# A change to a kernel

A Trainium2 kernel in Tile. Each change is traced through the code before it is run; then its result is given, and at the end why.

## The inputs

From the reference program:

~~~python
D_MODEL = 1024
BATCH = 1
SEQ = 1024
DEPTH = 1
NSA_HEADS = 8
NSA_KV_GROUPS = 2
NSA_HEAD_DIM = 64
CMP_BLOCK = 32
CMP_STRIDE = 16
CMP_HIDDEN = 128
SEL_BLOCK = 64
SEL_TOPK = 8
WINDOW = 512
Q_BLOCK = 128
GLA_HEADS = 4
GLA_DK = 64
GLA_DV = 128
GLA_CHUNK = 64
GLA_LOWRANK = 16
GLA_TAU = 16.0
D_FF = 2816
EPS = 1e-6
NEG_INF = -1e30
FORCE = 1e9
NSA_Q_W = NSA_HEADS * NSA_HEAD_DIM
NSA_KV_W = NSA_KV_GROUPS * NSA_HEAD_DIM
GLA_K_W = GLA_HEADS * GLA_DK
GLA_V_W = GLA_HEADS * GLA_DV
D_MIX = NSA_Q_W + GLA_V_W
IN_SPLITS = (NSA_Q_W, NSA_KV_W, NSA_KV_W, NSA_KV_W, NSA_KV_W, NSA_KV_W, NSA_KV_W, NSA_HEADS * 3, GLA_K_W, GLA_K_W, GLA_V_W, GLA_V_W, GLA_LOWRANK)
D_IN_PROJ = sum(IN_SPLITS)
kernel_name = 'nsa_gla_macaron_hybrid'
_drawn_inputs = setup_inputs
def setup_inputs(seed: int = 0) -> dict:
    key = jax.random.key(seed)
    ks = jax.random.split(key, 24)
    f32 = jnp.float32
    def nrm(k, shape, scale):
        return jax.random.normal(k, shape, f32) * scale
    def gain(k, n):
        return 1.0 + 0.02 * jax.random.normal(k, (DEPTH, n), f32)
    L = DEPTH
    return {
        'x': nrm(ks[0], (BATCH, SEQ, D_MODEL), 1.0),
        'ffn1_norm': gain(ks[1], D_MODEL),
        'ffn1_w_gate': nrm(ks[2], (L, D_MODEL, D_FF), D_MODEL ** -0.5),
        'ffn1_w_up': nrm(ks[3], (L, D_MODEL, D_FF), D_MODEL ** -0.5),
        'ffn1_w_down': nrm(ks[4], (L, D_FF, D_MODEL), D_FF ** -0.5),
        'mix_norm': gain(ks[5], D_MODEL),
        'w_in': nrm(ks[6], (L, D_MODEL, D_IN_PROJ), D_MODEL ** -0.5),
        'nsa_pe_k': nrm(ks[7], (L, CMP_BLOCK, NSA_HEAD_DIM), 0.02),
        'nsa_w1_k': nrm(ks[8], (L, CMP_BLOCK * NSA_HEAD_DIM, CMP_HIDDEN), (CMP_BLOCK * NSA_HEAD_DIM) ** -0.5),
        'nsa_w2_k': nrm(ks[9], (L, CMP_HIDDEN, NSA_HEAD_DIM), CMP_HIDDEN ** -0.5),
        'nsa_pe_v': nrm(ks[10], (L, CMP_BLOCK, NSA_HEAD_DIM), 0.02),
        'nsa_w1_v': nrm(ks[11], (L, CMP_BLOCK * NSA_HEAD_DIM, CMP_HIDDEN), (CMP_BLOCK * NSA_HEAD_DIM) ** -0.5),
        'nsa_w2_v': nrm(ks[12], (L, CMP_HIDDEN, NSA_HEAD_DIM), CMP_HIDDEN ** -0.5),
        'gla_w_a2': nrm(ks[13], (L, GLA_LOWRANK, GLA_K_W), GLA_LOWRANK ** -0.5),
        'gla_b_a': nrm(ks[14], (L, GLA_K_W), 0.1),
        'gla_norm': gain(ks[15], GLA_DV),
        'w_out': nrm(ks[16], (L, D_MIX, D_MODEL), D_MIX ** -0.5),
        'ffn2_norm': gain(ks[17], D_MODEL),
        'ffn2_w_gate': nrm(ks[18], (L, D_MODEL, D_FF), D_MODEL ** -0.5),
        'ffn2_w_up': nrm(ks[19], (L, D_MODEL, D_FF), D_MODEL ** -0.5),
        'ffn2_w_down': nrm(ks[20], (L, D_FF, D_MODEL), D_FF ** -0.5),
        'final_norm': 1.0 + 0.02 * jax.random.normal(ks[21], (D_MODEL,), f32),
    }
def setup_inputs(seed=0):
    import zlib
    import numpy as np
    out = dict(_drawn_inputs(seed))
    spreads = {}
    factors = {'ffn1_norm': 5.148,
     'mix_norm': 3.223,
     'nsa_pe_k': 200.0,
     'nsa_pe_v': 200.0,
     'gla_b_a': 3.404,
     'gla_norm': 21.069,
     'ffn2_norm': 29.276,
     'final_norm': 20.714}
    for name, (base, spread) in spreads.items():
        noise = np.random.default_rng([zlib.crc32(name.encode()), seed]).standard_normal(out[name].shape)
        drawn = base * np.exp(spread * noise) if base else spread * noise
        out[name] = __import__('jax').numpy.asarray(drawn.astype(out[name].dtype))
    for name, factor in factors.items():
        out[name] = (out[name] * factor).astype(out[name].dtype)
    return out
~~~

## The kernel

This version passes the check below. Parts that the changes do not touch are left out, as marked.

~~~python
from contextlib import ExitStack
import concourse.bass as bass
import concourse.tile as tile
from concourse import mybir
F32 = mybir.dt.float32
R32 = mybir.dt.float32r
BF = mybir.dt.bfloat16
I32 = mybir.dt.int32
AF = mybir.ActivationFunctionType
OP = mybir.AluOpType
AX = mybir.AxisListType
PSUM = bass.MemoryType.PSUM
D = 1024
T = 1024
KT = 8
FT = 22
EPS = 1e-6
# ... lines 18 to 24 stand in the diff
EQ = ((0, 0), (0, 1), (1, 0), (2, 0), (1, 1))
PRE, APART, DELAY, QUAD, LA, LB, LC, LD, SD, SE, AHEAD, QM, PA, PB, Y1, Y2, TB, CD, CE, CF, YY, WF, NY = 2, 8, 8, 2, 1, 2, 2, 3, 0, 2, 3, 0, 6, 6, 4, 1, 3, 0, 0, 0, 8, 5, 0
PLAN = {0: "l", 1: "l", 2: "l", 3: "l", 4: "l", 5: "l", 6: "l", 7: "l", 14: "0s", 15: "s", 16: "0s", 17: "s", 18: "s",
        19: "0s", 20: "0s", 21: "s", 22: "x", 30: "1", 31: "1", 32: "1", 33: "1", 34: "y"}
LOOK = 4
AHEAD2 = 12
class Layer:
    def __init__(self, ctx, tc, ins, out, dbg):
        self.ctx, self.tc, self.nc = ctx, tc, tc.nc
        self.ins, self.out, self.dbg = ins, out, dbg
        nc = self.nc
        pool = lambda name, bufs=1, **kw: ctx.enter_context(tc.tile_pool(name=name, bufs=bufs, **kw))
        self.const = pool("const")
        self.ident = self.const.tile([128, 128], F32, name="ident")
        self.ones = self.const.tile([128, 1], F32, name="ones")
        self.gains = self.const.tile([128, 4, KT], F32, name="gains")
        self.mhalf = self.const.tile([128, 4], F32, name="mhalf")
        self.small = pool("small", 2)
        self.nt = pool("nt", 2)
        self.raw = pool("raw", 3)
        self.ps = pool("ps", 1, space=PSUM)
        self.pp = None
        self.dram = pool("dram", 1, space=bass.MemoryType.DRAM)
        self.ring = [None] * 6
        self.vacant, self.home, self.stacks = [], {}, []
        self.nbank = self.reserve = 0
        self.side, self.owed, self.turn = [], 0, False
        ctx.enter_context(tc.manual_schedule())
    def tick(self, n=1):
        for _ in range(n):
            self.settle()
            if self.owed and (self.turn or not self.side):
                self.owed -= 1
                self.fetch()
                self.turn = False
            elif self.side:
                self.turn = True
                try:
                    next(self.side[0])
                except StopIteration:
                    self.side.pop(0)
    def drain(self):
        while self.side:
            self.tick()
    def later(self, n):
        self.owed += n
    def weight(self, i):
        while self.wnext <= i:
            self.owed -= 1
            self.fetch()
        if any(w is self.wtile[i] for w, _ in self.wrest):
            self.settle()
        return self.wtile[i]
    def load_consts(self):
        nc = self.nc
        nc.vector.memset(self.mhalf, -0.5)
        nc.gpsimd.dma_start(self.ident, self.ins["c_ident"])
    def round_consts(self):
        for n in ("qx", "bias"):
            src = self.ins[f"c_{n}"]
            t = self.dram.tile(list(src.shape), R32, name=n)
            self.nc.gpsimd.dma_start(t, src)
            setattr(self, n, t)
    def open_slots(self, n, kind, side="left"):
        stack = ExitStack()
        new = []
        for i in range(n):
            pool = stack.enter_context(self.tc.tile_pool(name=f"{kind}{len(self.stacks)}_{i}", bufs=1, side=side))
            new.append((pool, kind))
        self.stacks.append((stack, new))
        self.vacant += new
    def close_slots(self):
        stack, old = self.stacks.pop()
        for s in old:
            self.vacant.remove(s)
        stack.close()
    def room(self, kinds):
        return sum(s[1] in kinds for s in self.vacant)
    def take(self, kinds, name, dt=R32, shape=(128, 2, 512)):
        for k in kinds:
# ... lines 105 to 111 left out
    def free(self, *tiles):
        for t in tiles:
            self.vacant.append(self.home.pop(id(t))[1])
    def home_of(self, t):
        return self.home.get(id(t))
    def pairs(self, j):
        if self.ring[j] is None:
            self.ring[j] = []
            for _ in range(2):
                s = next(s for s in self.vacant if s[1] == self.ringkind)
# ... lines 122 to 128 left out
    def open_banks(self, pairs):
        if self.pp:
            self.pp[0].close()
        stack = ExitStack()
        self.pp = stack, stack.enter_context(self.tc.tile_pool(name="pp" + "12"[pairs], bufs=1, space=PSUM))
    def pair(self):
        return self.pp[1].tile([128, 2, 512], F32, name="pair", tag="s", bufs=2)
    def one_bank(self, i):
        return (self.ps if i < 4 else self.pp[1]).tile([128, 512], F32, name="bank", tag=f"b{i}")
# ... lines 138 to 145 left out
        mm(ps, w[0], x[0], start=first, stop=False, skip_group_check=True)
        mm(ps, w[0], x[1], start=False, stop=False, skip_group_check=True)
        mm(ps, w[1], x[0], start=False, stop=last, skip_group_check=True)
# ... lines 149 to 156 left out
    def fetch(self, n=1):
        for _ in range(n):
# ... lines 159 to 177 left out
    def squares(self, st, x, ts, k, eng, first="acc"):
# ... lines 179 to 182 left out
        elif n == 1 and first == "acc":
            sq = self.nt.tile([128, 512], F32, name="acc", bufs=1)
# ... lines 185 to 188 left out
        st.setdefault("sums", []).append(sq)
        if len(st["sums"]) > 2:
            acc, prev, _ = st["sums"]
# ... lines 192 to 218 left out
    def norm(self, st, x, h, which, half, bank=3, inplace=False, wait=0, pace=1):
# ... lines 220 to 222 left out
        for _ in range(1 + wait):
# ... lines 224 to 226 left out
    def normed(self, rb, x, h, which, half, inplace=False, pace=1):
# ... lines 228 to 230 left out
        for k in range(KT + 2):
            if k > 1:
                lows.pop(0)()
# ... lines 234 to 238 left out
            for _ in range(int((k + 1) * pace) - int(k * pace)):
# ... lines 240 to 249 left out
    def combine(self, x, B, std, pace=1):
# ... lines 251 to 254 left out
        def step(n=1):
            clock[0] += n * pace
            while clock[0] >= 1:
# ... lines 258 to 267 left out
        for name, k0, ts in (("T2", 4, hi), ("T3", 0, hi), ("T1", 0, lo), ("T4", 4, lo)):
            while self.room("TA") < (5 if self.pos[0] >= 8 * std - 2 else 9):
                self.reserve = 4 * (self.pos[0] >= 8 * std)
                if lows:
                    lows.pop(0)()
                yield
            self.reserve = 0
            t = [self.take("TA", name) for _ in range(4)]
            for k in range(4):
# ... lines 277 to 279 left out
                if len(lows) == 2:
                    lows.pop(0)()
# ... lines 282 to 284 left out
        while lows:
            lows.pop(0)()
            yield from step()
    def ffn(self, w, B, rb, std, late, load, raws, hooks):
        nc = self.nc
        S, V, G, W, X, Y, Z, Q, L = [], {}, [], {}, {}, {}, {}, {}, {}
# ... lines 291 to 295 left out
        def stock():
            if not S:
                S.extend(self.take("TA", "S", F32) for _ in range(2))
            return S
        def sums(f, what):
            g, u = raws[f]
            a11, a12, a21, a22 = g[:, :512], g[:, 512:], u[:, :512], u[:, 512:]
            if what:
                V[f] = [self.take("RTA", "v", F32) for _ in range(2)]
# ... lines 305 to 313 left out
        def ready(f, q, kinds):
# ... lines 315 to 319 left out
            t = W[f, q] = self.take(kinds, "wt")
            nc.scalar.activation(t[:, 0], a, AF.Copy)
            def low():
# ... lines 323 to 325 left out
                if q == "A22":
                    self.free(raws.pop(f)[1])
# ... lines 328 to 334 left out
        def product(f, q, b, bank, first, last, post=None, keep=False):
            def mm():
                for _ in range(999):
# ... lines 338 to 346 left out
                if not keep:
                    self.free(W.pop((f, q)))
            seq.append(((f, q), lambda kinds: ready(f, q, kinds), mm, post))
        def extra():
            if not G:
                G.extend(self.take("TA", "g", F32) for _ in range(2))
# ... lines 353 to 357 left out
        def sums2(f, t0, t1):
# ... lines 359 to 366 left out
            k, l = f - HK, L.pop(f)
# ... lines 368 to 374 left out
        def partner(f):
            if HK <= f < FT:
                L[f] = self.take("RTA", "l", F32)
                send(L[f], tb[f - HK])
        def plain(f, half):
            def gate():
                z, u = Q.pop((f, half))
                scale = None if half else rb()
                t0 = L[f][:, 0] if half else extra()[1][:, f % 2]
                t = self.nt.tile([128, 512], F32, name="acc", bufs=1) if half else t0
# ... lines 385 to 392 left out
                if half:
                    sums2(f, t0, t)
                    self.free(L.pop(f))
                else:
                    send(bd[1][f], t)
            def bank(m):
                if (f, half) not in Q:
                    Q[f, half] = banks2()
                if half and m and f not in L:
                    L[f] = self.take("TA", "l", F32)
                    send(L[f][:, 0], bd[1][f])
                return Q[f, half][m]
            kind = "u" if "u11" in B and not half else ""
            for m in range(2):
                for i in range(2):
                    product(f, f"A{m + 1}{i + 1}", f"{kind}{i + 1}{half + 1}", lambda m=m: bank(m), i == 0, i == 1,
# ... lines 409 to 411 left out
        def strassen(f):
# ... lines 413 to 421 left out
            def p1():
                st["a"] = self.nt.tile([128, 512], F32, name="hf")
                snap(st["a"], X[f])
            def p2():
                a = st["a"]
                t = st["t"] = extra()[1][:, f % 2]
                nc.vector.tensor_tensor(a, Z.pop(f), a, OP.add)
# ... lines 429 to 435 left out
            def p3():
                z = X.pop(f)
                t = st["t1"] = self.nt.tile([128, 512], F32, name="acc", bufs=1)
# ... lines 439 to 443 left out
            def p4():
                t = st["t"]
                nc.vector.tensor_tensor(G[0][:, 0], Y.pop(f), G[0][:, 0], OP.add)
# ... lines 447 to 449 left out
            return {1: lambda: product(f, "A11", "11", pair, True, True, p1),
# ... lines 451 to 473 left out
        def stream(room, n=99):
            while loads and n and self.room("TA") > room and (len(have) < AHEAD2 or not room):
                key, srcs = loads.pop(0)
                t = have[key] = self.take("TA", "in", F32)
# ... lines 478 to 480 left out
        def need(key):
            while key not in have and loads:
                stream(0, 1)
            return have[key]
        def used(key):
            uses[key] -= 1
            if not uses[key]:
                self.free(have.pop(key))
        a2, b2, s2 = {}, {}, {}
        def hi_lo(src, kinds, name):
            t = self.take(kinds, name)
            nc.scalar.activation(t[:, 0], src, AF.Copy)
            return t, lambda: minus(t[:, 1], src, t[:, 0].bitcast(F32))
        def ready2(q, k, kinds):
# ... lines 495 to 502 left out
            if q == 6:
                r, a22 = need(("R", k)), need((("w", 6), j))[:, i]
                if j not in s2:
                    s2[j] = self.take("TA", "s2", F32)
# ... lines 507 to 533 left out
        def second(q, k):
# ... lines 535 to 546 left out
            def done(ks):
                for k in ks:
                    self.free(a2.pop((q, k)), b2.pop((q, k)))
# ... lines 550 to 555 left out
            def whole():
# ... lines 557 to 559 left out
                done((k,))
# ... lines 561 to 566 left out
            if k == HK - 1:
# ... lines 568 to 571 left out
                seq.append((("3", 4), None, lambda: done(last), None))
# ... lines 573 to 629 left out
        def go():
            for i, (key, _, mm, post) in enumerate(seq):
                while at_[0] < len(seq) and at_[0] <= i + LOOK and step(i):
# ... lines 633 to 642 left out
                if key[0] == FT - 1 and key[1] in gone:
                    self.free(*B.pop(gone[key[1]]))
# ... lines 645 to 707 left out
    def gla(self, h, qk, la, gv, wr, og_dram, one, work):
# ... lines 709 to 728 left out
        def decay2(i, b):
            ts = slice(i * 128, i * 128 + 128)
            eb = work.tile([128, 2, 128], F32, name="eb", bufs=3)
            nc.scalar.activation(eb, b, AF.Exp)
            ki = work.tile([128, 2, 128], F32, name="ki")
            nc.scalar.activation(ki, b, AF.Exp, scale=-1.0)
            bl = work.tile([128, 4, 1], F32, name="bl")
            b4 = b.rearrange("p a (c t) -> p (a c) t", c=2)
            nc.vector.tensor_copy(bl, b4[:, :, 63:64])
            es = work.tile([128, 4, 64], F32, name="es")
# ... lines 739 to 756 left out
        def scores2(i, A, kp):
            am = A_sb[i % 2]
            nc.vector.copy_predicated(am, amask[:, None, None, :].to_broadcast([128, 2, 2, 128]), A)
            kt = work.tile([128, 2, 128], F32, name="kt")
# ... lines 761 to 781 left out
        def finish(i, o, sg):
            og = self.nt.tile([128, 512], F32, name="acc", bufs=1).rearrange("p (h t) -> p h t", h=4)
            for j in range(2):
                nc.scalar.activation(og.rearrange("p (r j) t -> p j r t", j=2)[:, j], o[j], AF.Square)
            ss = work.tile([128, 4], F32, name="ss")
# ... lines 787 to 794 left out
        def out(i, og, parts):
            n = 4 // len(parts)
            ot = work.tile([128, 2, 512], R32, name="ot", bufs=1)
# ... lines 798 to 821 left out
        for i in range(8):
# ... lines 823 to 845 left out
            sg = work.tile([128, 4, 128], F32, name="sg", bufs=1)
# ... lines 847 to 859 left out
    def compress(self, X, Kc, Vc, one):
# ... lines 861 to 863 left out
        W = []
# ... lines 865 to 870 left out
        def product(b):
            w1, _, pe = W[b]
            m = one.tile([128, 16, 128], F32, name="m", bufs=1)
# ... lines 874 to 964 left out
    def compressed(self, b, Q, masks, scr, small, bank, out, pcd, seld):
# ... lines 966 to 1000 left out
            t = scr[:, 512:768].rearrange("p (r g n) -> p r g n", r=2, g=2)
            pr = p.rearrange("p (r g) n -> p r g n", g=2)
            nc.gpsimd.tensor_tensor(t, pr[:, :2], pr[:, 2:], OP.add)
            ip = scr[:, 768:896].rearrange("p (g s f) -> p g s f", g=2, f=4)
            nc.gpsimd.tensor_tensor(ip.rearrange("p g s f -> p g (s f)"), t[:, 0], t[:, 1], OP.add)
            nc.gpsimd.tensor_tensor(p, p, many(gc), OP.mult)
            yield
            yield
            keep = cs[:, 0:64].rearrange("p (b s) -> p b s", b=4)
            add = cs[:, 64:128].rearrange("p (b s) -> p b s", b=4)
            im = word(32, 32).rearrange("p (g s) -> p g s", g=2)
            nc.vector.tensor_reduce(im, ip, AX.X, OP.add)
            nc.vector.tensor_tensor(im[:, :, 1:], im[:, :, 1:], ip[:, :, :15, 3], OP.add)
            nc.vector.tensor_tensor(im, im, keep[:, b - 4, None, :].to_broadcast([128, 2, 16]), OP.mult)
            nc.vector.tensor_tensor(im, im, add[:, b - 4, None, :].to_broadcast([128, 2, 16]), OP.add)
            yield
        for _ in range(Y2):
            yield
        pT = bank()
        for r in range(4):
            nc.tensor.transpose(pT[:, r * 128:r * 128 + 128],
                                p[:, 2 * r:2 * r + 2].rearrange("p g n -> p (g n)"), self.ident)
        if b >= 4:
            tri = cm[:, 256:512].rearrange("p (j i) -> p j i", i=16)[:, None].to_broadcast([128, 2, 16, 16])
            rk = word(64, 32).rearrange("p (g s) -> p g s", g=2)
            c1, c2 = [scr[:, o:o + 256].bitcast(BF).rearrange("p (g j i) -> p g j i", g=2, j=16) for o in (512, 768)]
            vi = im[:, :, None, :].to_broadcast([128, 2, 16, 16])
            vj = im[:, :, :, None].to_broadcast([128, 2, 16, 16])
            nc.vector.tensor_tensor(c1, vi, vj, OP.is_equal)
            nc.vector.tensor_tensor(c2, vi, vj, OP.is_gt)
            yield
            nc.vector.tensor_tensor(c1, c1, tri, OP.mult)
            nc.vector.tensor_tensor(c1, c1, c2, OP.add)
            yield
            nc.vector.tensor_reduce(rk, c1, AX.X, OP.add)
            sel = word(96, 32)
            nc.vector.tensor_scalar(sel.rearrange("p (s g) -> p g s", g=2), rk, 7.5, NEG, op0=OP.is_ge, op1=OP.mult)
        yield
        pt = out()
        f = scr[:, :512]
        nc.scalar.activation(f, pT, AF.Copy)
        yield
        nc.scalar.activation(pt[:, 0], f, AF.Copy)
        yield
        nc.gpsimd.tensor_tensor(pt[:, 1], f, pt[:, 0].bitcast(F32), OP.subtract)
        if b >= 4:
            for _ in range(Y1):
                yield
            sT = bank()[:32, :128]
            nc.tensor.transpose(sT, sel, self.ident)
            yield
            sv = scr[:32, 512:640]
            nc.scalar.activation(sv.bitcast(R32), sT, AF.Copy)
            nc.scalar.dma_start(seld[b - 4].rearrange("s g t -> (s g) t"), sv)
        yield
        yield
        nc.gpsimd.dma_start(pcd[b], pt.bitcast(F32))
    def braid(self, chains, apart, delay):
        chains, live, wait = list(chains), {}, 0
        for _ in range(delay):
            yield
        while chains or live:
            wait -= 1
            if chains and wait <= 0 and chains[0][0] not in live:
                slot, c = chains.pop(0)
                live[slot] = c
                wait = apart
            for slot in list(live):
                try:
                    next(live[slot])
                except StopIteration:
                    del live[slot]
            yield
    def attention(self, queries, Q, pcd, K1, K2, V, og_dram, h0, masks):
        nc, tc, ins, gates, Vc = self.nc, self.tc, self.ins, self.gates, self.Vc
        with ExitStack() as ctx:
            pp = ctx.enter_context(tc.tile_pool(name="pp", bufs=PB))
            tp = ctx.enter_context(tc.tile_pool(name="tp", bufs=5))
            one = ctx.enter_context(tc.tile_pool(name="one", bufs=1))
            sp = ctx.enter_context(tc.tile_pool(name="sp", bufs=2))
            cm, idb, cs = masks
            md, mw = cm[:, :128], cm[:, 128:256]
            cnt = [0, 0]
            def soft(b, br, rs, g, Q):
                lo = max(0, b - 4) if br else 0
                n = (b + 1 - lo) * 128
                nr = len(rs)
                nch = 2 if n > 512 else 1
                w = n // nch
                s = self.pair()
                if nr == 4:
                    s = s.rearrange("p c (i w) -> p (c i) w", i=2)
                per = 2 if nr == 4 else 1
                for i, r in enumerate(rs):
                    for c in range(nch):
                        k0 = lo * 128 + c * w
                        for j, kk in enumerate((K1, K2)):
                            nc.tensor.matmul(s[:, i + c, :w], Q[:, j, r], kk[br, g][:, k0:k0 + w],
                                             start=(j == 0 and i % per == 0), stop=False, skip_group_check=True)
                    masks = [(n - 128, md)]
                    if br and b >= 4:
                        masks.append((0, mw))
                    for m0, m in masks:
                        c = i + m0 // w
                        o0 = m0 % w
                        nc.tensor.matmul(s[:, c, o0:o0 + 128], idb, m, start=False, stop=(i % per == per - 1),
                                         skip_group_check=True)
                sv = s[:, :nr * nch, :w]
                if nr * n > 640 or not br:
                    p = pp.tile([128, 1024], F32, name="p", tag="p0", bufs=PA)
                else:
                    p = pp.tile([128, 640], F32, name="p", tag="p1")
                p = p[:, :nr * n].rearrange("p (r n) -> p r n", r=nr)
                den = sp.tile([128, 4], F32, name="den1", bufs=4)
                nm = sp.tile([128, 4], F32, name="nm1", bufs=4)
                def top():
                    if nr == 1:
                        nc.vector.tensor_reduce(nm[:, :1], sv, AX.XY, OP.max, negate=True)
                    else:
                        nc.vector.tensor_reduce(nm[:, :nr], sv, AX.X, OP.max, negate=True)
                def exp():
                    for i in range(nr):
                        nc.scalar.activation(p[:, i].rearrange("p (c w) -> p c w", c=nch), sv[:, i * nch:i * nch + nch],
                                             AF.Exp, bias=nm[:, i:i + 1], accum_out=den[:, i:i + 1])
                def scale():
                    rd = sp.tile([128, 4], F32, name="rd", bufs=4)
                    nc.vector.reciprocal(rd[:, :nr], den[:, :nr])
                    for i, r in enumerate(rs):
                        hd = g * 4 + r
                        gt = gates[:, b, hd * 3 + 1 + br:hd * 3 + 2 + br]
                        eng = nc.vector if b < SD or b < SE and i == 0 else nc.gpsimd
                        eng.tensor_scalar(p[:, i], p[:, i], rd[:, i:i + 1], gt, op0=OP.mult, op1=OP.mult)
                return dict(p=[p[:, i] for i in range(nr)], lo=lo, nk=n // 128, top=top, exp=exp, scale=scale)
            mm = nc.tensor.matmul
            late, slot, stored = [], [0], [0]
            def flush(keep=0):
                while len(late) > keep:
                    if keep and late[0][0] and ends and ends[-1][1] == slot[0]:
                        return
                    late.pop(0)[1]()
            def tiles(b, br, g, P, st):
                lo, nk = P[0]["lo"], P[0]["nk"]
                heads = [p for u in P for p in u["p"]]
                def step(k):
                    cnt[0] += 1
                    t = self.one_bank((0, 1, 3)[cnt[0] % TB])
                    for r in range(4):
                        nc.tensor.transpose(t[:, r * 128:r * 128 + 128], heads[r][:, k * 128:k * 128 + 128],
                                            self.ident)
                    yield
                    pt = tp.tile([128, 2, 512], R32, name="pt", tag="pt")
                    if b < CF and k == 0:
                        nc.vector.tensor_copy(pt[:, 0], t)
                    else:
                        nc.scalar.activation(pt[:, 0], t, AF.Copy)
                    yield
                    nc.vector.tensor_tensor(pt[:, 1], t, pt[:, 0].bitcast(F32), OP.subtract)
                    def product():
                        if br and k == 0:
                            st["o", g] = self.one_bank(2)
                            mm(st["o", g], Vc[:, g], st["pc"][:, g], start=True, stop=False, skip_group_check=True)
                        o, v = st["o", g], V[:, lo + k, 2 * br + g]
                        last = not br and k == nk - 1
                        mm(o, v, pt[:, 0], start=False, stop=False, skip_group_check=True)
                        mm(o, v, pt[:, 1], start=False, stop=last, skip_group_check=True)
                        if last:
                            ends.append((collect(b, g, o), slot[0]))
                            next(ends[-1][0])
                    late.append((br and k == 0, product))
                    yield
                return [step(k) for k in range(nk)]
            def collect(b, g, o):
                f = self.nt.tile([128, 512], F32, name="sq")
                if b < CD:
                    nc.vector.tensor_copy(f, o)
                else:
                    nc.scalar.activation(f, o, AF.Copy)
                yield
                lo = self.nt.tile([128, 512], F32, name="hf")[:64]
                nc.scalar.activation(lo, f[64:], AF.Copy)
                yield
                nc.gpsimd.tensor_tensor(lo, f[:64], lo, OP.add)
                yield
                hi = self.nt.tile([128, 512], F32, name="hf")[:64]
                if b < CE:
                    nc.vector.tensor_copy(hi.bitcast(R32), lo)
                else:
                    nc.scalar.activation(hi.bitcast(R32), lo, AF.Copy)
                yield
                nc.gpsimd.tensor_tensor(lo.bitcast(R32), lo, hi, OP.subtract)
                half, ts = b // 4, slice(b % 4 * 128, b % 4 * 128 + 128)
                eng = nc.gpsimd if (b, g) == ORDER[-1] else nc.sync
                for s, t in enumerate((hi, lo)):
                    eng.dma_start(og_dram[half][g * 64:g * 64 + 64, s, 0:4, ts],
                                  t.rearrange("p (r t) -> p r t", r=4))
                stored[0] += half == 0
            ends, res = [], {}
            units = [(b, g, br, rs) for b, g in ORDER for br in (1, 0)
                     for rs in (((0, 1, 2, 3),) if b < QUAD else ((0, 1), (2, 3)) if b < 4 else ((0,), (1,), (2,), (3,)))]
            def step_ends():
                for _ in range(2 * len(ends) - 1):
                    if ends and next(ends[0][0], ends) is ends:
                        ends.pop(0)
            def first_half():
                if stored[0] == 8:
                    stored[0] = 0
                    for k in range(KT):
                        nc.sync.dma_start(h0[k].bitcast(F32), og_dram[0][:, :, k])
            def scores(n):
                if n >= len(units):
                    return None
                b, g, br, rs = units[n]
                if rs[0] == 0 and br:
                    i = ORDER.index((b, g)) + AHEAD
                    if i < 16:
                        Q[ORDER[i]] = queries(*ORDER[i])
                if rs[0] == 0 and br and b not in res:
                    pc = tp.tile([128, 2, 512], R32, name="pct", tag="pct", bufs=3)
                    for i in range(4):
                        nc.sync.dma_start(pc[i % 2 * 64:i % 2 * 64 + 64, i // 2].bitcast(F32),
                                          pcd[b, i // 2 * 64:i // 2 * 64 + 64, i % 2])
                    res[b] = {"pc": pc}
                return soft(b, br, rs, g, Q[b, g])
            work, done, prev, P = [], [], None, {}
            nxt = scores(0)
            for n, (b, g, br, rs) in enumerate(units):
                cur, slot[0] = nxt, n
                for d in done:
                    d[0] += 1
                if done and done[0][0] > (LA if b < QUAD else LB if b < 4 else LC if b == 4 else LD):
                    work += done.pop(0)[1]
                    quota, owed = max(len(work) * len(rs) / 4, QM), 0.5
                take = []
                if work:
                    owed += quota
                    take = [work.pop(0) for _ in range(min(int(owed), len(work)))]
                    owed -= len(take)
                cur["top"]()
                if prev:
                    prev["scale"]()
                for t in 2 * take[:2]:
                    next(t)
                cur["exp"]()
                for t in take[:2]:
                    next(t)
                nxt = scores(n + 1)
                flush(2)
                for t in take[2:]:
                    for _ in range(3):
                        next(t)
                flush(2)
                prev = cur
                step_ends()
                P.setdefault((b, g, br), []).append(cur)
                if rs[-1] == 3:
                    done.append([0, tiles(b, br, g, P[b, g, br], res[b])])
                if (b, g, br, rs[0]) == (*ORDER[-2], 1, 0):
                    self.weights(self.wproj)
                    self.owed = 0
                    self.raws(0)
                if n == len(units) - WF:
                    self.fetch()
                elif n > len(units) - WF:
                    self.settle()
                first_half()
            prev["scale"]()
            for _, d in done:
                work += d
            for t in work:
                for _ in t:
                    pass
                flush(2)
                step_ends()
                first_half()
            flush()
        return step_ends, ends
    def mixer(self, x, h, w, free_x, new_x):
        nc, tc, ins = self.nc, self.tc, self.ins
        xs = self.xs
        Qfd = self.dram.tile([8, 128, 4, 128], F32, name="Qfd")
        Q1d = self.dram.tile([8, 2, 128, 4, 128], F32, name="Q1d")
        og = [self.dram.tile([128, 2, KT, 512], F32, name=f"og{i}") for i in range(2)]
        c0 = ExitStack()
        with ExitStack() as c2:
            gp = c2.enter_context(tc.tile_pool(name="gp", bufs=1))
            la = gp.tile([128, 8, 256], F32, name="la")
            qk = gp.tile([128, 4, T], F32, name="qk")
            with ExitStack() as c1:
                one = c1.enter_context(tc.tile_pool(name="one", bufs=1))
                gsT = one.tile([64, T], F32, name="gsT")
                unit = one.tile([64, 1], F32, name="unit")
                nc.gpsimd.dma_start(unit, ins["c_unit"])
                X = [one.tile([128, 2, 8, 64], F32, name=f"X{b}") for b in range(2)]
                def ev(i, half, p):
                    ts = slice(half * 512, half * 512 + 512)
                    if i == 0:
                        nc.scalar.activation(gsT[:, ts], p[:64], AF.Identity, bias=unit)
                    elif i > 2:
                        nc.scalar.activation(qk[:, i - 3, ts], p, AF.Copy, scale=0.125 if i < 5 else 1.0)
                    else:
                        p2 = p.rearrange("p (n j e) -> p n j e", j=8, e=2)
                        for g in range(2):
                            for e in range(2):
                                f = nc.vector.tensor_copy if e else nc.scalar.copy
                                f(X[i - 1][e * 64:e * 64 + 64, g, :, half * 32:half * 32 + 32]
                                  .rearrange("p j n -> p n j"), p2[g * 64:g * 64 + 64, :, :, e])
                for half in range(2):
                    if half:
                        self.drain()
                    for i in range(3 if half else 6):
                        ev(i, half, self.fm(w + i, 64 if i == 0 else 128, h, half))
                        if half:
                            self.later(1)
                free_x()
                mc = c0.enter_context(tc.tile_pool(name="mc", bufs=1, side="right"))
                gates = self.gates = mc.tile([128, 8, 32], F32, name="gates")
                Kc = self.Kc = mc.tile([128, 2, 64], F32, name="Kc")
                Vc = self.Vc = mc.tile([128, 2, 128], R32, name="Vc")
                cp = c1.enter_context(tc.tile_pool(name="cp", bufs=2))
                wa = cp.tile([32, 256], F32, name="wa", bufs=1)
                nc.gpsimd.dma_start(wa, ins["w_a2"])
                comp = self.compress(X, Kc, Vc, cp)
                next(comp)
                next(comp)
                self.side.append(self.braid([(0, self.gates_and_decays(gsT, gates, la, wa)), (1, comp)], 4, 0))
                for i, half in ((3, 1), (4, 1), (5, 1), (6, 0), (6, 1)):
                    ev(i, half, self.fm(w + i, 128, h, half))
                    if half:
                        self.later(1)
                self.drain()
            gq = c2.enter_context(tc.tile_pool(name="gq", bufs=1))
            work = c2.enter_context(tc.tile_pool(name="work", bufs=2))
            gv = gq.tile([128, 8, 512], F32, name="gv")
            gla = self.gla(h, qk, la, gv, w + 11, og, gq, work)
            next(gla)
# ... lines 1336 to 1341 left out
            next(gla)
# ... lines 1343 to 1346 left out
            for _ in gla:
                pass
        with ExitStack() as c3:
            kp = c3.enter_context(tc.tile_pool(name="kp", bufs=1, side="right"))
            K1 = {(b, g): kp.tile([128, T], R32, name=f"K1{b}{g}") for b in range(2) for g in range(2)}
            K2 = {(b, g): kp.tile([128, T], R32, name=f"K2{b}{g}") for b in range(2) for g in range(2)}
            vp = c3.enter_context(tc.tile_pool(name="vp", bufs=1, side="right"))
# ... lines 1354 to 1360 left out
            qp = c3.enter_context(tc.tile_pool(name="qp", bufs=4, side="right"))
# ... lines 1362 to 1388 left out
            def start(half):
# ... lines 1390 to 1394 left out
                else:
                    while due:
                        load(due.pop(0))
            def chain(n, slot):
                b = EARLY[n]
                while n not in Qf or slot > 1 and HF[1] not in there:
                    yield
                if not room:
                    words = self.nt.tile([128, 512], F32, name="acc", bufs=1)
                    pairs = [self.pair() for _ in range(2)]
# ... lines 1405 to 1412 left out
                for e in c:
                    if e and n + PRE < len(EARLY):
                        load(n + PRE)
                    elif e and n + 1 == len(EARLY):
                        Q.update({c: queries(*c) for c in ORDER[:AHEAD]})
                    yield
            self.away.update({w + 21: 4, w + 22: 5})
            with tc.tile_pool(name="st", bufs=1, side="right") as st:
# ... lines 1421 to 1429 left out
            h = [[self.take("T", "h") for _ in range(KT)]]
# ... lines 1431 to 1434 left out
        h.append([self.take("A", "h") for _ in range(KT)])
# ... lines 1436 to 1441 left out
        while ends:
# ... lines 1443 to 1452 left out
    def run(self, ffn=True):
        nc, tc, ins = self.nc, self.tc, self.ins
        st = [None]
        def new_x():
            st[0] = ExitStack()
            p = st[0].enter_context(tc.tile_pool(name="xp", bufs=1, side="right"))
# ... lines 1459 to 1466 left out
        h = [[self.take("AT", "h") for _ in range(KT)] for _ in range(2)]
        raws = {}
        def one(w, f, m, cut=None):
            t = self.take("RTA", "up", F32, (128, 1024)) if m else self.raw.tile([128, 1024], F32, name="raw", tag="raw")
            raws.setdefault(f, [None, None])[m] = t
# ... lines 1472 to 1509 left out
        def first(std):
            clock = [0]
            def until(t):
                while clock[0] < t:
# ... lines 1514 to 1516 left out
            rb = rms_of[0] = self.take("TA", "rb", F32)
            for half, t0 in enumerate((0, 24)):
                yield from until(t0)
                if half:
                    for _ in range(2):
                        next(rms[0])
                for k in range(KT):
                    if half and t0 + k == 28:
                        for _ in range(2):
                            next(rms[0])
# ... lines 1527 to 1532 left out
            for _ in range(2):
                next(rms[1])
            yield from until(40)
            for _ in range(2):
                next(rms[1])
# ... lines 1538 to 1544 left out
            while self.pos[0] < 4 * std:
                yield
            lows = []
            for k in range(KT + 2):
                if k > 1:
                    lows.pop(0)()
# ... lines 1551 to 1556 left out
            while self.pos[0] < 8 * std:
# ... lines 1558 to 1562 left out
        def post(ts, ot):
            half, xx = ts.start // 512, xb[0]
            if acc[0] is None:
                acc[0] = self.take("TA", "acc", F32)
            if "acc" not in ns2[half]:
                ns2[half]["acc"] = self.nt.tile([128, 512], F32, name="acc", bufs=1) if half else acc[0][:, 0]
# ... lines 1569 to 1576 left out
        def mixed(half):
            hm[half] = [self.take("A", "h") for _ in range(KT)]
# ... lines 1579 to 1592 left out
        step, settle, go = self.ffn(w1, B, lambda: rms_of[0][:, 0], std, 5, loader(w1), raws,
                                    {"post": post, "x": again(ins["xT"]), (10, "A22"): self.round_consts,
                                     ("2", 3, 2): lambda: self.raws(0), ("3", 0): lambda: self.later(2),
                                     (std, "A11"): lambda: self.free(*B.pop("12"), rms_of[0])})
# ... lines 1597 to 1600 left out
        while hm[1] is None:
# ... lines 1602 to 1611 left out
        def second(x):
            for half in range(2):
                if half:
                    while hg[1] is None:
# ... lines 1616 to 1620 left out
        def finish(st, ts, bank, wait):
            x = xb[0]
            for _ in range(wait):
# ... lines 1624 to 1633 left out
        def post2(ts, ot):
            half = ts.start // 512
            if acc[0] is None:
                acc[0] = self.take("TA", "acc", F32)
            if half and ot < 4 and ts.start not in out:
                out[ts.start] = {"n": 4, "sums": [acc[0][:, 1, ts.start - 512:ts.stop - 512]]}
            st = out.setdefault(ts.start if half and ot < 4 else half, {"acc": acc[0][:, half]})
# ... lines 1641 to 1646 left out
        step, settle, go = self.ffn(w2, B, lambda: None, std, 1, loader(w2), raws,
                            {"post": post2, "x": again(xs), "parts": (slice(0, 256), slice(256, 512)), (std, "A11"): lambda: self.free(*B.pop("12"))})
        for half in range(2):
# ... lines 1650 to 1666 left out
            hg[half] = [self.take("AT" if half else "TA", "h") for _ in range(KT)]
# ... lines 1668 to 1674 left out
        while self.stacks:
            self.close_slots()
        free_x()
        self.pp[0].close()
# ... lines 1679 to 1694 left out
    at = dict(q=0, kc=512, vc=640, ks=768, vs=896, kw=1024, vw=1152, gn=1280, gq=1304, gk=1560, gv=1816,
              gr=2328, ga=2840)
# ... lines 1697 to 1701 left out
    tiles = [feat(np.concatenate([col("ga", 0, 16), zero(16), col("gn", 0, 24), zero(72)], 1))]
# ... lines 1703 to 1729 left out
    same = (i[:, None] <= i[None]) & (i[:, None] // 64 == i[None] // 64)
# ... lines 1731 to 1761 left out
def kernel(**inputs):
# ... lines 1763 to 1767 left out
    for name, a in pack(inputs).items():
        arrays[f"in_{name}_dram"] = a
        ins[name] = nc.dram_tensor(f"in_{name}_dram", a.shape, mybir.dt.from_np(a.dtype),
                                   kind="ExternalInput").ap()
    out = nc.dram_tensor("out_0_dram", (128, KT, T), F32, kind="ExternalOutput").ap()
# ... lines 1773 to 1777 left out
~~~

## The check

Each version is built for the chip and then run in the instruction-level simulator with its race detector on. The run must end, and the outputs must be finite and agree with the reference within bounds. A version can fail by a data race, a semaphore race, a deadlock, NaN or inf, wrong values, a read of memory that it has not written, or a refusal by the build. The simulator fills memory that was never written with NaN and refuses most reads of bytes that still belong to an earlier tile. Tile gives a tile its slot at its first write; tiles of one tag take their slots in the order in which the code first writes them, while other ready work may be reordered; a deadlock over slots is found when the kernel is built. The race detector takes semaphore waits and drains, with what follows from them, as order. Queue order serves between TensorE's matmuls and transposes, except in the row-tile case below; on another engine it does not order a compute instruction's write after an earlier compute instruction's read, whatever the distance. It also counts as data races, when nothing orders them, two engines on one PSUM bank and 32-partition quadrant, reads included; two matmuls from different row tiles of one tiling mode into one bank and quadrant; and two Pool instructions in which different Q7 cores both read or both write the same 16 partitions, the cores being counted from each operand's start partition. A wait on an engine's compute instruction covers its earlier compute instructions. Most reads of SBUF or PSUM bytes last written under another tensor's name are refused, padding included.

## Change 1, to the kernel above

~~~diff
--- before.py
+++ after.py
@@ -18,7 +18,7 @@
 NEG = -1e30
 EARLY = (4, 5, 6, 7, 0, 1, 2, 3)
 SLOT = (0, 1, 0, 1, 2, 3, 0, 1)
-ORDER = [(b, g) for b in (4, 0, 1, 2, 3, 5, 6, 7) for g in range(2)]
+ORDER = [(b, g) for b in (4, 0, 5, 2, 3, 6, 1, 7) for g in range(2)]
 SCR = (3, 0)
 LAST = ((0, 512), (512, 768), (768, 1024))
 HF = (1, 0)
~~~

### Trace

1. The single hunk permutes the `b` sequence in `ORDER` from 4,0,1,2,3,5,6,7 to 4,0,5,2,3,6,1,7. It changes the order of `units`, of `queries`, of the `pct` loads, of the `first_half` trigger, and above all which units contend for tags `p0`, `p1`, `pt` and banks b0, b1, b3. No shape or space total changes.

2. Constants by position: QUAD=2, LA=1, LB=2, LC=2, LD=3, AHEAD=3, QM=0, PA=6, PB=6, TB=3. Units are quads for b<2, pairs for b=2,3 and singles for b>=4. New numbering: b=4 is 0-15, b=0 is 16-19, b=5 is 20-35, b=2 is 36-43, b=3 is 44-51, b=6 is 52-67, b=1 is 68-71, b=7 is 72-87.

3. Does the first-half load still see all its stores? `stored[0] += half == 0` counts eight collects with b<4. The last is now b=1, before b=7 completes, and `if stored[0] == 8` still gates the reads of `og_dram[0]`. `ORDER[-1]` and `ORDER[-2]` remain (7,1) and (7,0). The early (7,0) hook for `self.weights` is unmoved. This closes on the counter.

4. Queries and `pct`: `i = ORDER.index((b, g)) + AHEAD` goes by index, so each Q is made before use. `res[b]` is filled at the first unit of each b, and b stays contiguous. The body of `queries` is left out.

5. Tags of `p`: `nr * n > 640 or not br` gives `p0`. For b=5, br=1 has n=640, so `p1`; br=0 has n=768, so `p0`. For b=2, nr*n=768, so every unit is `p0`. The new neighbours 5 then 2 therefore place four `p0` tiles directly before a run of `p0` tiles.

6. Counts at that seam. (5,1,1) is appended to `done` at unit 31 and popped at 35, with 5 steps and quota 1.25. The takes are 1, 2, 1 in units 35, 36, 37, leaving one. (5,1,0) is appended at unit 35; its counter exceeds LB=2 at unit 38. Then work is 1+6=7, quota is 7*2/4=3.5, owed is 4, and four are taken: (5,1,1) k4 and (5,1,0) k0 before the exp, k1 and k2 after it. Unit 39 takes k3, k4 and, after its exp, k5.

7. Are six `p0` slots enough at unit 38? Tiles of units 32,33,34,35 are held until k5 is transposed, and units 36 and 37 hold two more. That is six. `cur["exp"]()` of unit 38 is the first write of a seventh. It waits for unit 32's tile, whose last reader is the k5 transpose in unit 39.

8. Can k5's transpose run first? It uses the same bank as k2, by `(0, 1, 3)[cnt[0] % TB]`. k2's bank is emptied through `nc.scalar.activation(pt[:, 0], t, AF.Copy)`, a ScalarE instruction written after unit 38's exp. The Trainium skill's PSUM page gives ScalarE a strict FIFO. With streams emitted as written, exp 38 waits on k5, k5 on k2's copy, and that copy sits behind exp 38: a cycle.

9. Did the old order ever need seven? At 3 then 5, b=5 begins on `p1`. At 4 then 0, unit 17 takes all six steps with five `p0` tiles live. In the pair run, a group starting at unit a pops at a+4 and is finished at a+5, with exactly six live. In the singles run, `p1` peaks at six, since the last transposes at the tenth unit precede its exp. The old plan fits exactly.

10. Another seam: 6 then 1. (6,1,1) pops at 67; takes are 1 and 2, leaving two. At unit 69 (6,1,0) pops, work is 9, quota 9, all taken. `flush(2)` leaves two late products, then seven steps run without a flush: nine live `pt` against 5. The sixth waits for the first's product; the ninth's transposes need the sixth's bank, and on TensorE they are written before that product. A second cycle. The old maximum was six live, which did not reach it.

11. The open point is `tc.manual_schedule()`: a scheduler free to hoist the later steps could break both cycles, since neither is a pure data cycle. The name and the exact fit in step 9 suggest written order is kept.

12. Forecast: a slot deadlock, met first at unit 38 over `p0` and again at unit 69 over `pt`. No unordered access or wrong index was found.

Verdict before the run: it deadlocks (chance of passing: 9 in 100).

### Result

The version deadlocked.

~~~text
DeadlockException: Deadlock detected!
Tile p_9280 (needed by I-9309, InstActivation from kernel.py::1123) is waiting for a slot of tag 'p0' of pool 'pp' (bufs=6); all of that tag's slots are held by p_9096, p_9122, p_9154, p_9180, p_9215, p_9249.
Tile bank_9359 (needed by I-9360, InstMatmult from kernel.py::1148) is waiting for a slot of tag 'b0' of pool 'ps' (bufs=1); all of that tag's slots are held by bank_9327.
If the tiles on a line above must be live at the same time, raise bufs= for their tag or give some of them another tag.
  line 1773, in kernel: with tile.TileContext(nc) as tc:
~~~

## Trying a fix

Steps 6 to 8 of the trace found this fault: p_9280 is the `p0` tile that the exp of unit 38 first writes, its six holders are the tiles of units 32 to 37, and bank_9359 is likely the k5 bank, waiting for bank_9327 of k2. Step 10 gives the second seam, over `pt` at unit 69. Both are mended.

~~~diff
--- before.py
+++ after.py
@@ -1136,5 +1136,5 @@
             def flush(keep=0):
                 while len(late) > keep:
-                    if keep and late[0][0] and ends and ends[-1][1] == slot[0]:
+                    if keep and len(late) < 4 and late[0][0] and ends and ends[-1][1] == slot[0]:
                         return
                     late.pop(0)[1]()
@@ -1228,5 +1228,9 @@
                 for d in done:
                     d[0] += 1
-                if done and done[0][0] > (LA if b < QUAD else LB if b < 4 else LC if b == 4 else LD):
+                if b < 4 < units[n - 1][0]:
+                    work += [t for _, d in done for t in d]
+                    done = []
+                    quota, owed = len(work), 0
+                elif done and done[0][0] > (LA if b < QUAD else LB if b < 4 else LC if b == 4 else LD):
                     work += done.pop(0)[1]
                     quota, owed = max(len(work) * len(rs) / 4, QM), 0.5
@@ -1249,5 +1253,5 @@
                     for _ in range(3):
                         next(t)
-                flush(2)
+                    flush(2)
                 prev = cur
                 step_ends()
~~~

Units 36 and 68 now take all pending steps, 10 and 11, so at most five `p0` tiles live at their exps and none of the old ones at the next. Flushing after each extra step, with the hold ended at four late products, keeps `pt` within five. Counted onward, `p0` and `p1` peak at six and `sq` at two. No space is added. The risk is a left-out user of the later `h0` load, or an unseen race. Chance of passing: 80 in 100.

The patched version passed the check.

The run shows the slot deadlock gone; the three hunks ran only together, so none is proven alone, and nothing ran on a chip. The patch cures the fault and keeps the new `ORDER`, giving up the spread of steps over units at both seams. "waiting for bank_9327 of k2" is likely wrong: by the ids it is k4 waiting for k1. `b < 4 < units[n - 1][0]` skips pairs placed directly after b=4.

## Why change 1 failed

The deciding rule is that the release of a slot must not depend on an instruction queued behind the one that waits for it. It rests on the written order and on the strict FIFO that the Trainium skill's PSUM page gives ScalarE. A release merely written later on another engine is harmless if nothing ties it back. Before the change, singles with LD=3 never came directly before pairs or quads.

On a chip. The build stops while the instructions are being ordered, so no program exists and nothing reaches a chip.

The trace in hindsight. Steps 6 to 8 decided it, and their counts stand: unit 38, six tiles, a bank reused three steps later. Step 8 followed k5 and k2; the ids point rather to k4 behind k1, an earlier transpose in the same queue, so its link is true but likely not the reported pair.

Step 9 has two false counts. The first is "the last transposes at the tenth unit". With takes 1, 2, 1, 1 from a+7, they fall in a+10, the eleventh unit; the peak of six is right. The second is "exactly six live" in the pair run. The last transposes of a group, in unit a+5, are all among `take[:2]` and so are written before that unit's exp; the peak in written order is five, at the exp of a+4. The singles run is what fills all six slots, so the old plan still fits exactly.

Step 10's second cycle (nine `pt` tiles against 5) was not reached by the build. In the patched version the steps of (6,1,0) are taken at unit 68 with a flush after each extra one, so its count no longer arises; no run showed that cycle by itself. The result settles step 11's doubt: the written order was kept here.

To carry over. When a change reorders work of different grain over shared slot tags, recount at each new seam the live tiles per tag, and check that nothing which the release of the oldest tile needs, the last reader's bank included, is queued behind the next first write.
